# A change to a kernel

A Trainium2 kernel in raw Bass. Each change is traced through the code before it is run; then its result is given, and at the end why.

## The inputs

From the reference program:

~~~python
D_MODEL = 1024
BATCH = 1
SEQ = 512
DEPTH = 1
CHUNK = 64
Q_BLOCK = 128
D_FF = 2816
EPS = 1e-6
GLA_HEADS = 4
GLA_DK = 48
GLA_DV = 96
GLA_RANK = 16
GLA_GATE_NORM = 16.0
DIFF_HEADS = 4
DIFF_DQK = 48
DIFF_DV = 96
CONV_DIM = 256
CONV_WIDTH = 3
NUM_BUCKETS = 32
MAX_DISTANCE = 128
GLA_WIDTH = GLA_HEADS * GLA_DV
DIFF_WIDTH = DIFF_HEADS * DIFF_DV
MIX_WIDTH = GLA_WIDTH + DIFF_WIDTH + CONV_DIM
IN_SPLITS = (GLA_HEADS * GLA_DK, GLA_HEADS * GLA_DK, GLA_WIDTH, GLA_RANK, GLA_WIDTH,
             DIFF_HEADS * 2 * DIFF_DQK, DIFF_HEADS * 2 * DIFF_DQK, DIFF_WIDTH,
             CONV_DIM, CONV_DIM, CONV_DIM)
N_IN = 3088
kernel_name = "hybrid_gla_diffattn_shortconv_macaron"
_drawn_inputs = setup_inputs
def setup_inputs(seed: int = 0) -> dict:
    key = jax.random.key(seed)
    ks = jax.random.split(key, 32)
    f32 = jnp.float32
    def nrm(i, shape, scale):
        return jax.random.normal(ks[i], shape, f32) * scale
    def gain(i, shape):
        return 1.0 + 0.02 * jax.random.normal(ks[i], shape, f32)
    L = DEPTH
    return {
        "x": nrm(0, (BATCH, SEQ, D_MODEL), 1.0),
        "ffn1_norm": gain(1, (L, D_MODEL)),
        "ffn1_gate": nrm(2, (L, D_MODEL, D_FF), D_MODEL ** -0.5),
        "ffn1_up": nrm(3, (L, D_MODEL, D_FF), D_MODEL ** -0.5),
        "ffn1_down": nrm(4, (L, D_FF, D_MODEL), D_FF ** -0.5),
        "mix_norm": gain(5, (L, D_MODEL)),
        "w_in": nrm(6, (L, D_MODEL, N_IN), D_MODEL ** -0.5),
        "gla_gk_up": nrm(7, (L, GLA_RANK, GLA_HEADS * GLA_DK), GLA_RANK ** -0.5),
        "gla_gk_bias": nrm(8, (L, GLA_HEADS * GLA_DK), 0.1),
        "gla_norm": gain(9, (L, GLA_DV)),
        "diff_lambda_q1": nrm(10, (L, DIFF_DQK), 0.1),
        "diff_lambda_k1": nrm(11, (L, DIFF_DQK), 0.1),
        "diff_lambda_q2": nrm(12, (L, DIFF_DQK), 0.1),
        "diff_lambda_k2": nrm(13, (L, DIFF_DQK), 0.1),
        "diff_subln": gain(14, (L, DIFF_DV)),
        "rel_bias": nrm(15, (NUM_BUCKETS, DIFF_HEADS), 0.5),
        "conv_w": nrm(16, (L, CONV_WIDTH, CONV_DIM), CONV_WIDTH ** -0.5),
        "w_out": nrm(17, (L, MIX_WIDTH, D_MODEL), MIX_WIDTH ** -0.5),
        "ffn2_norm": gain(18, (L, D_MODEL)),
        "ffn2_gate": nrm(19, (L, D_MODEL, D_FF), D_MODEL ** -0.5),
        "ffn2_up": nrm(20, (L, D_MODEL, D_FF), D_MODEL ** -0.5),
        "ffn2_down": nrm(21, (L, D_FF, D_MODEL), D_FF ** -0.5),
        "final_norm": gain(22, (D_MODEL,)),
    }
def setup_inputs(seed=0):
    import zlib
    import numpy as np
    out = dict(_drawn_inputs(seed))
    spreads = {}
    factors = {'ffn1_norm': 4.591,
     'gla_gk_bias': 4.232,
     'gla_norm': 8.0,
     'diff_subln': 7.666,
     'ffn2_norm': 8.0,
     'final_norm': 2.822}
    for name, (base, spread) in spreads.items():
        noise = np.random.default_rng([zlib.crc32(name.encode()), seed]).standard_normal(out[name].shape)
        drawn = base * np.exp(spread * noise) if base else spread * noise
        out[name] = __import__('jax').numpy.asarray(drawn.astype(out[name].dtype))
    for name, factor in factors.items():
        out[name] = (out[name] * factor).astype(out[name].dtype)
    return out
~~~

## The kernel

This version passes the check below. Parts that the changes do not touch are left out, as marked.

~~~python
import math
from contextlib import ExitStack
import numpy as np
import concourse.bass as bass
from concourse import mybir
F32 = mybir.dt.float32
F32R = mybir.dt.float32r
U32 = mybir.dt.uint32
ACT = mybir.ActivationFunctionType
ALU = mybir.AluOpType
AX_X = mybir.AxisListType.X
P = 128
D = 1024
S = 512
FF = 2816
KT = D // P
FT = FF // P
# ... lines 18 to 27 left out
UPW = KT * P
NATW = 3 * GW
SLOTW = max(UPW, NATW)
# ... lines 31 to 34 left out
PLAIN = 4
FAST = FT - PLAIN
# ... lines 37 to 39 left out
PAIR_SLABS = 6
DOWN_SLABS = PAIR_SLABS * KT // 2
DOWN_BANKS = [(6, 2), (4, 5)]
PIECES = 4
PIECEW = UPW // PIECES
# ... lines 45 to 53 left out
DN1 = UP1 + 2 * PLAIN + FAST
MX = DN1 + DOWN_SLABS
WO = MX + NMIX
UP2 = WO + KT
DN2 = UP2 + 2 * PLAIN + FAST
END = DN2 + DOWN_SLABS
# ... lines 60 to 85 left out
def slab_width(s):
    if s < DN1 or WO <= s < DN2:
        return UPW
# ... lines 89 to 91 left out
    return UPW if kind[0] == "T" else kind[3] * GW
def down_tiles(d):
    q, i = divmod(d, PAIR_SLABS)
    if q == KT // 2 - 1:
        m, i = KT - 2 + i // 3, i % 3
        return [(m, kk) for kk in range(8 * i, min(8 * i + 8, FT))]
    return [(2 * q + b, kk) for kk in range(4 * i, min(4 * i + 4, FT)) for b in range(2)]
def build_layer(nc, xT, up_w, down_w, t_w, nat_w, out_w, gains, gk_up, gk_bias, gla_gain, diff_gain,
                lam_qk, rel_bias, conv_w, onehot, decay_mats, level_masks, ident_c, out):
    tvec = nc.dram_tensor("bias_by_distance", (HEADS * COPIES, 5 * P), F32, kind="Internal")
    with ExitStack() as ctx:
        def sb(name, shape, dt=F32, stack=ctx):
            return stack.enter_context(nc.sbuf_tensor(name, shape, dt))
        def sem(name):
            return ctx.enter_context(nc.semaphore(name))
        xg_hi = sb("xg_hi", [P, KT, S], F32R)
        xg_lo = sb("xg_lo", [P, KT, S], F32R)
        w_hi = sb("w_hi", [P, 2, SLOTW], F32R)
# ... lines 110 to 120 stand in the diff
            snap = sb("snap", [P, 3, HALF], stack=st)
            sq = sb("sq", [P, S], stack=st)
# ... lines 123 to 131 stand in the diff
        mixed_hi = sb("mixed_hi", [P, KT, S], F32R)
        mixed_lo = sb("mixed_lo", [P, KT, S], F32R)
        odiff = sb("odiff", [P, NB, GW])
        gqk = sb("gqk", [P, 4, S])
        gv = sb("gv", [P, NB, GW])
        ggate = sb("ggate", [P, NB, GW])
        dmat = sb("dmat", [P, 8, P], F32R)
        glog_hi = sb("glog_hi", [P, NB, 2 * P], F32R)
        glog_lo = sb("glog_lo", [P, NB, 2 * P], F32R)
        states = sb("states", [P, 2, NCHUNK - 1, 2 * DV])
        small = sb("small", [P, 160])
        with ExitStack() as st:
            dbias = sb("dbias", [P, HEADS, S], stack=st)
            dqk = sb("dqk", [P, 2, 2, S], stack=st)
            u = sb("u", [P, 3, 2, S], stack=st)
            pT = sb("pT", [P, 2, S], stack=st)
            dv = sb("dv", [P, NB, GW], stack=st)
        last_hi, last_lo = (t[:].rearrange("p k (m c) -> p (k m) c", c=P)[:, 0:FT, :] for t in (xg_hi, xg_lo))
# ... lines 150 to 157 left out
        raw = sb("raw", [P, 2, SLOTW])
# ... lines 159 to 174 left out
        tv_s, onehot_s = tv[:], tv[0:32]
        lamin = sb("lamin", [DK, 4])
        lamprod = sb("lamprod", [DK, 2])
        a_full = e_dec
        gv_flat = gv[:].rearrange("p b f -> p (b f)")
        dmat_in = gv_flat[:, 0:8 * P].rearrange("p (m t) -> p m t", t=P)
        bias_row, gkup = gv_flat[:, 8 * P:10 * P], gv_flat[:, 10 * P:12 * P]
        gate_tmp = ggate[:].rearrange("p b f -> p (b f)")[:, 0:NB * 2 * P]
        glog_flat = e_dec[:, 0:2, :].rearrange("p a s -> p (a s)")
        glog = glog_flat.rearrange("p (b f) -> p b f", f=2 * P)
        afull = a_full[:, 0:4, :].rearrange("p a (b t) -> p (a b) t", t=P)
        ps = ctx.enter_context(nc.psum_tensor("ps", [P, 8, S], F32))
        ps8 = ps[:, 4:6, :].rearrange("p a (m t) -> p (a m) t", t=P)
        STAT = 7
        start_sq = [sq_sum[:], gate_s[:, 0, :], gate_s[:, 1, :], h[:, FT - 2, :], h[:, FT - 1, :], sq[:], rinv[:],
                    h[:, FT - 3, :]]
        a1 = h[:, 8:12, :]
        s_raw = h[:, 12:20, :].rearrange("p (j a) s -> p j (a s)", a=2).rearrange("p j (q t) -> p j q t", t=HALF)
        h_hi = [h_hi_w[:, kk, :] for kk in (0, 1, 4, 5, 2, 3)] + [h_hi_s[:, kk, :] for kk in range(2 * KT)]
        A_BANK, B_BANK, C_BANK = (0, 1), (2, 3), (4, 5)
        first_slabs = [(first_raw[:], first_hi[:], first_lo[:]), (raw[:, 1, :], w_hi[:, 1, :], w_lo[:, 1, :])]
        x_loaded = [sem(f"x_loaded{k}") for k in range(KT)]
        start_loaded = sem("start_loaded")
        mix_loaded, masks_loaded = sem("mix_loaded"), sem("masks_loaded")
        bias_stored = sem("bias_stored")
        bias_loaded = sem("bias_loaded")
        raw_loaded = [sem("raw_loaded0"), sem("raw_loaded1")]
        piece_loaded = [sem(f"piece_loaded{q}") for q in range(PIECES)]
        piece_hi, piece_lo = sem("piece_hi"), sem("piece_lo")
        out_stored = sem("out_stored")
        consts_set = sem("consts_set")
        hi_ready, lo_ready, slab_used = sem("hi_ready"), sem("lo_ready"), sem("slab_used")
        x_updated, squared, sq_added = sem("x_updated"), sem("squared"), sem("sq_added")
        diag_ready, products_q_ready = sem("diag_ready"), sem("products_q_ready")
        glog_hi_ready, glog_lo_ready, dmat_ready = sem("glog_hi_ready"), sem("glog_lo_ready"), sem("dmat_ready")
        final_squared, xgain_ready = sem("final_squared"), sem("xgain_ready")
        start_squared = sem("start_squared")
# ... lines 212 to 216 left out
        m1_done, m3_done, m4_done, m5_done, m6_done, m7_done = (sem(f"m{i}_done") for i in (1, 3, 4, 5, 6, 7))
        snap_ready = [sem(f"snap{i}_ready") for i in range(3)]
        u_loaded = [sem("u_loaded0"), sem("u_loaded1")]
        ga_hi, gb_hi, gc_hi = sem("ga_hi"), sem("gb_hi"), sem("gc_hi")
        ga_lo, gb_lo, gc_lo = sem("ga_lo"), sem("gb_lo"), sem("gc_lo")
        t1_ready, t2_ready, t3_ready, t4_ready = (sem(f"t{i}_ready") for i in (1, 2, 3, 4))
        c11_added, c11_scaled, c21_scaled = sem("c11_added"), sem("c11_scaled"), sem("c21_scaled")
# ... lines 224 to 226 left out
        silu_done, h_ready = sem("silu_done"), sem("h_ready")
        h_hi_ready, h_lo_ready = sem("h_hi_ready"), sem("h_lo_ready")
# ... lines 229 to 241 left out
        mixT_ready, mix_hi_ready, mix_lo_ready = sem("mixT_ready"), sem("mix_hi_ready"), sem("mix_lo_ready")
        dve_result = sem("dve_result")
        block = ctx.enter_context(nc.Block())
        def level_bank(n):
            return 6 - 2 * (n % 7 // 2 % 2), n % 7 % 2 * NB * CHUNK
        def slot(s):
            return s % 2
        def loads(s):
            return 16 * (s // 2)
        @block.sync
        def _(sp):
            def load(s, src, n=0):
                if not (isinstance(n, int) and s + n < 3):
                    sp.wait_ge(lo_ready, n + (s - 1))
                w = slab_width(s)
                sp.dma_start(raw[:, slot(s), 0:w], src[:, 0:w]).then_inc(raw_loaded[slot(s)], 16)
# ... lines 258 to 264 stand in the diff
                    sp.wait_ge(gc_lo, v + (FAST * f - 1))
                sp.dma_start(raw_u[:, b, :], up_w[f, v + PLAIN, 1]).then_inc(u_loaded[b], 16)
            def load_ffn(f, up0, dn0):
                for m in range(2 if up0 == 0 else 0, PLAIN):
                    for half in range(2):
                        load(up0 + 2 * m + half, up_w[f, m, half])
                for b in range(2):
                    load_unit(f, up0, b, 0)
                with sp.Fori(1, FAST // 2) as i:
                    for b in range(2):
                        load_unit(f, up0, b, i)
                for d in range(DOWN_SLABS):
                    if d < 2:
                        sp.wait_ge(t4_ready, FAST * (f + 1) - 1 + d)
                    load(dn0 + d, down_w[f, d])
            for k in range(KT):
                sp.dma_start(x[:, k, :], xT[k]).then_inc(x_loaded[k], 16)
            load(2, up_w[0, 1, 0])
            for dst, src in ((ident[:], ident_c), (onehot_s, onehot), (relb[:], rel_bias), (lamin[:], lam_qk),
                             (convw[:], conv_w), (gla_g[:], gla_gain), (diff_g[:], diff_gain)):
                sp.dma_start(dst, src).then_inc(start_loaded, 16)
            load(3, up_w[0, 1, 1])
            load_ffn(0, UP1, DN1)
            for j, kind in enumerate(MIX):
                if kind[0] == "T":
                    load(MX + j, t_w[kind[1]])
                else:
                    load(MX + j, nat_w[kind[1], :, kind[2] * GW:(kind[2] + kind[3]) * GW])
                if j == 1:
                    sp.wait_ge(bias_stored, 16)
            with sp.Fori(0, KT // 2) as i:
                for half in range(2):
                    load(WO + half, out_w[2 * i + half], 2 * i)
            load_ffn(1, UP2, DN2)
            for c in range(2):
                for k in range(0, KT, 2):
                    on_dve, all_dve = sum(FINAL_ON_DVE[:k + 2]), sum(FINAL_ON_DVE)
                    sp.wait_ge(final_ready, c * all_dve + on_dve)
                    sp.wait_ge(pool_final, min(c * (KT - all_dve) + k + 2 - on_dve, 2 * (KT - all_dve)))
                    sp.dma_start(out[k:k + 2, :, half_tokens(c)].rearrange("k p s -> p k s"),
                                 x[:, k:k + 2, half_tokens(c)]).then_inc(out_stored, 16)
            sp.wait_ge(out_stored, 16 * KT)
        @block.gpsimd
        def _(pool):
            def square_tile(phase, k):
                n = KT * phase
                if isinstance(k, int) and k == 0:
# ... lines 312 to 328 left out
            def sums(f, up0, b, i):
                v = 2 * i + b
                s = up0 + 2 * PLAIN + b
                pool.wait_ge(raw_loaded[slot(s)], 16 * i + loads(s))
                pool.wait_ge(u_loaded[b], 16 * i + 16 * (FAST // 2 * f + 1))
                if not (isinstance(i, int) and v + f == 0):
                    pool.wait_ge(ga_lo, v + FAST * f)
                pool.tensor_tensor(t_raw[:, T1, :], raw[:, slot(s), 0:HW], raw_u[:, b, 0:HW], ALU.add)\
                    .then_inc(t1_ready, 1)
                if not (isinstance(i, int) and v + f == 0):
                    pool.wait_ge(gb_lo, v + FAST * f)
                pool.tensor_tensor(t_raw[:, T3, :], raw_u[:, b, 0:HW], raw_u[:, b, HW:UPW], ALU.add)\
# ... lines 341 to 352 left out
            pool.wait_ge(slab_used, MX)
# ... lines 354 to 379 left out
        def _(pe):
# ... lines 381 to 386 left out
            def part(s, lo, hi):
                return w_hi[:, slot(s), lo:hi], w_lo[:, slot(s), lo:hi]
# ... lines 389 to 411 left out
            def first_pair():
                for k in range(KT):
                    q, rest = divmod(k, KT // PIECES)
# ... lines 415 to 420 left out
                    for s, (_, hi, lo) in enumerate(first_slabs):
# ... lines 422 to 424 left out
                        if k == KT - 1:
                            last.then_inc(slab_used, 1)
# ... lines 427 to 436 left out
            def ffn_up(f, up0):
                phase = 2 * f
                def pair(m):
                    b = m % 2
                    first = m == 0
                    if m + f >= 2:
                        pe.wait_ge(gate_scaled, PLAIN * f + m - 1)
                        pe.wait_ge(h_ready, FT * f + m - 1)
                    g = up0 + 2 * m
                    last = product(g, b, KT * phase if first else None)
                    last.then_inc(slab_used, 1)
# ... lines 448 to 451 left out
                    last.then_inc(slab_used, 1)
# ... lines 453 to 464 left out
                def m1_m2(i, b):
                    v = 2 * i + b
                    s = up0 + 2 * PLAIN + b
                    g_hi, g_lo = w_hi[:, slot(s), :], w_lo[:, slot(s), :]
                    if isinstance(i, int) and i == 0:
                        pe.wait_ge(gate_scaled, PLAIN * f + PLAIN - 1 + b)
# ... lines 471 to 473 left out
                    blocks(A_BANK[b], x_block(0, 0), g_hi[:, 0:HW], g_lo[:, 0:HW], True).then_inc(m1_done, 1)
                    if not (isinstance(i, int) and i == 0):
                        pe.wait_ge(c11_added, v + (FAST * f - 1))
                    blocks(C_BANK[b], x_block(HK, 0), g_hi[:, HW:UPW], g_lo[:, HW:UPW], True)\
                        .then_inc(slab_used, 1)
                def m4_m3(i, b):
# ... lines 480 to 482 left out
                    blocks(A_BANK[b], x_block(HK, 1), sum_hi[:, T4, :], sum_lo[:, T4, :], False)\
# ... lines 484 to 487 left out
                def m6_m5_m7(i, b):
                    v = 2 * i + b
                    if isinstance(i, int) and v == 0:
                        pe.wait_ge(s_lo_ready, HK * (f + 1))
                    pe.wait_ge(ga_lo, v + (FAST * f + 1))
                    pe.wait_ge(snap_ready[0], v + (FAST * f + 1))
                    blocks(A_BANK[b], s_block(S2), sum_hi[:, T2, :], sum_lo[:, T2, :], False)\
                        .then_inc(m6_done, 1)
                    if isinstance(i, int) and i == 0:
                        pe.wait_ge(h_ready, FT * f + PLAIN - 1 + b)
# ... lines 498 to 501 left out
                    pe.wait_ge(gb_lo, v + (FAST * f + 1))
                    pe.wait_ge(snap_ready[1], v + (FAST * f + 1))
                    blocks(A_BANK[b], s_block(S3), sum_hi[:, T3, :], sum_lo[:, T3, :], False)\
# ... lines 505 to 509 left out
                for m in range(1, PLAIN):
# ... lines 511 to 528 left out
            def ffn_down(f, dn0):
# ... lines 530 to 532 left out
                for d in range(DOWN_SLABS - 3 * f):
                    q = d // PAIR_SLABS
                    if d % PAIR_SLABS == 0:
                        if q == 0:
                            pe.wait_ge(c12_done, FAST * (f + 1) - 1)
                        elif q == 1:
                            pe.wait_ge(c11_added, FAST * (f + 1))
# ... lines 540 to 542 left out
                    for i, (m, kk) in enumerate(down_tiles(d)):
                        if q == 0 and m == 0:
                            pe.wait_ge(h_lo_ready, FT * f + kk + 1)
                        last = three(ps[:, DOWN_BANKS[q % 2][m % 2], :], part(dn0 + d, i * P, (i + 1) * P),
                                     (h_hi[kk], h_lo[:, kk, :]), kk == 0, kk == FT - 1)
                    last.then_inc(slab_used, 1)
                if f:
                    last_tile(dn0 + DOWN_SLABS - 3)
# ... lines 551 to 564 left out
            def last_tile(s):
                pe.wait_ge(c21_scaled, 2 * FAST)
                for c in range(2):
                    t = half_tokens(c)
                    for kk in range(FT):
# ... lines 570 to 575 left out
                        last = three(ps[:, HALF_BANK[c], 0:HALF], (last_hi[:, kk, :], last_lo[:, kk, :]),
                                     (h_hi[kk][:, t], h_lo[:, kk, t]), kk == 0, kk == FT - 1)
# ... lines 578 to 585 left out
            def attention_scores(n):
                h, i = divmod(n, NB)
# ... lines 588 to 605 left out
            def attention_values(n):
                h, i = divmod(n, NB)
# ... lines 608 to 746 left out
            for j, kind in enumerate(MIX):
# ... lines 748 to 751 left out
                if kind[0] == "T":
# ... lines 753 to 762 left out
                    last.then_inc(slab_used, 1)
                else:
# ... lines 765 to 778 left out
                    last.then_inc(slab_used, 1)
# ... lines 780 to 785 left out
            def out_tile(m, b, n, first=False):
# ... lines 787 to 792 left out
                    last = three(ps[:, 2 + b, :], part(s, k * P, (k + 1) * P), (mixed_hi[:, k, :], mixed_lo[:, k, :]),
                                 q == 0, q == KT - 1)
                last.then_inc(slab_used, 1)
            for b in range(2):
                out_tile(b, b, 0, b == 0)
            with pe.Fori(1, KT // 2) as i:
                for b in range(2):
                    out_tile(2 * i + b, b, 2 * i)
            ffn_up(1, UP2)
            ffn_down(1, DN2)
        @block.scalar
        def _(act):
            act.dma_start(gain[:], gains).then_inc(gain_loaded, 16)
            for q in range(PIECES):
                for s, (first, _, _) in enumerate(first_slabs):
                    act.dma_start(first[:, piece(q)], up_w[0, 0, s][:, piece(q)]).then_inc(piece_loaded[q], 16)
# ... lines 809 to 816 stand in the diff
                if isinstance(s, int) and isinstance(n, int) and s >= END - 3:
                    k = KT * (s - (END - 3))
                    dst = last_hi[:, k:k + w // P, :].rearrange("p k c -> p (k c)")
                act.activation(dst, raw[:, slot(s), 0:w], ACT.Copy).then_inc(hi_ready, 1)
            def operand_hi(phase, k, gi):
                act.activation(xg_hi[:, k, :], x[:, k, :], ACT.Copy, scale=gain[:, gi, bass.ds(k, 1)])\
                    .then_inc(xg_hi_ready, 1)
            def final_square(k):
                act.wait_ge(sq_added, 3 * KT + k)
                act.activation(sq[:], x[:, k, :], ACT.Square).then_inc(final_squared, 1)
                act.wait_ge(final_squared, k + 1)
                act.activation(x[:, k, :], x[:, k, :], ACT.Copy, scale=gain[:, 3, bass.ds(k, 1)])\
                    .then_inc(xgain_ready, 1)
            def last_square(c):
                t, bank = half_tokens(c), LAST_STAT[c]
                act.wait_ge(x_updated, 3 * KT + c)
# ... lines 833 to 850 left out
            def ffn_up(f, up0):
                gi = 2 * f
                def pair(m):
                    s = up0 + 2 * m
                    if m + f:
                        split_hi(s + 2)
                    if m == 0:
                        if f == 0:
                            split_hi(s + 3)
                        root(2 * f)
                        if f:
                            split_hi(s + 3)
                        copy_rms(2 * f)
                    act.wait_ge(gate_scaled, PLAIN * f + m + 1)
                    act.activation(gate_s[:, m % 2, :], gate_s[:, m % 2, :], ACT.Silu).then_inc(silu_done, 1)
                    if m and m < PLAIN - 1:
                        split_hi(s + 3)
                    if m == 0:
# ... lines 869 to 875 stand in the diff
                    if m == PLAIN - 1:
                        ga(0, 0)
                        gb(0, 0)
                def ga(i, b):
                    v = 2 * i + b
                    act.wait_ge(t2_ready, v + (FAST * f + 1))
                    if not (isinstance(i, int) and v + f == 0):
                        act.wait_ge(m5_done, v + FAST * f)
                    act.activation(sum_hi[:, GA, :], t_raw[:, GA, :], ACT.Copy).then_inc(ga_hi, 1)
                def gb(i, b):
                    v = 2 * i + b
                    act.wait_ge(t3_ready, v + (FAST * f + 1))
                    if not (isinstance(i, int) and v + f == 0):
                        act.wait_ge(m7_done, v + FAST * f)
                    act.activation(sum_hi[:, GB, :], t_raw[:, GB, :], ACT.Copy).then_inc(gb_hi, 1)
                def take(q, i, b, bank, done, used):
                    v = 2 * i + b
                    act.wait_ge(done, v + (FAST * f + 1))
                    if not (isinstance(i, int) and v + f == 0):
                        act.wait_ge(used, v + FAST * f)
                    act.activation(snap[:, q, :], ps[:, bank[b], 0:HALF], ACT.Copy).then_inc(snap_ready[q], 1)
                def silu(i, b):
                    v = 2 * i + b
                    act.wait_ge(c11_scaled, v + (FAST * f + 1))
                    act.wait_ge(c21_scaled, v + (FAST * f + 1))
                    act.activation(gate_s[:, b, :], gate_s[:, b, :], ACT.Silu).then_inc(silu_done, 1)
                def unit(i, b, prev):
                    v = 2 * i + b
                    s = up0 + 2 * PLAIN + b
# ... lines 905 to 915 stand in the diff
                    act.wait_ge(t4_ready, v + (FAST * f + 1))
                    act.activation(sum_hi[:, GC, :], raw_u[:, b, :].rearrange("p (a c) -> p a c", a=2), ACT.Copy)\
                        .then_inc(gc_hi, 1)
                    take(1, i, b, A_BANK, m6_done, c12_done)
                    if not (isinstance(i, int) and v == FAST - 1):
                        ga(*((i, 1) if b == 0 else (i + 1, 0)))
                for m in range(PLAIN):
                    pair(m)
                    if f == 0 and m == 2:
                        act.wait_ge(start_mm, 1)
                        act.activation(lam[:, 0:2], ps[:, 7, 0:2], ACT.Exp, scale=float(D)).then_inc(start_act, 1)
                unit(0, 0, None)
                unit(0, 1, (0, 0))
                with act.Fori(1, FAST // 2 - 1) as i:
                    unit(i, 0, (i - 1, 1))
                    unit(i, 1, (i, 0))
                last = FAST // 2 - 1
                unit(last, 0, (last - 1, 1))
                unit(last, 1, (last, 0))
                take(2, last, 1, A_BANK, m7_done, c22_done)
            def split_h(f, kk):
# ... lines 937 to 943 stand in the diff
                    act.wait_ge(m3_done, FAST * (f + 1))
                act.wait_ge(h_ready, FT * f + kk + 1)
                act.activation(h_hi[kk], h[:, kk, :], ACT.Copy).then_inc(h_hi_ready, 1)
            def ffn_down(f, dn0, gi):
                phase = 2 * f + 1
                def operand(m):
                    act.wait_ge(x_updated, KT * (phase - 1) + m + 1)
                    if gi is None:
                        final_square(m)
                    else:
                        operand_hi(phase, m, gi)
                split_h(f, 0)
                split_h(f, 1)
                act.wait_ge(c21_scaled, FAST * (f + 1))
                act.activation(gate_s[:, 1, :], gate_s[:, 1, :], ACT.Silu).then_inc(silu_done, 1)
                split_hi(dn0 + 1)
                for kk in range(2, 6):
                    split_h(f, kk)
                split_hi(dn0 + 2)
                for kk in range(6, 12):
                    split_h(f, kk)
                split_hi(dn0 + 3)
                for kk in range(12, 17):
                    split_h(f, kk)
                split_hi(dn0 + 4)
                for kk in range(17, FT):
# ... lines 970 to 983 stand in the diff
                else:
                    operand(KT - 1)
            act.wait_ge(consts_set, 3)
            load_sqrt_table()
            act.wait_ge(gain_loaded, 16)
            for k in range(KT):
                q, rest = divmod(k, KT // PIECES)
                act.wait_ge(x_loaded[k], 16)
                operand_hi(0, k, 0)
                if rest == 0:
                    act.wait_ge(piece_loaded[q], 32)
                    for first, hi, _ in first_slabs:
                        act.activation(hi[:, piece(q)], first[:, piece(q)], ACT.Copy)\
                            .then_inc(piece_hi if q < PIECES - 1 else hi_ready, 1)
            split_hi(2)
# ... lines 999 to 1004 left out
            def attention_copies(n):
# ... lines 1006 to 1012 left out
                if 0 <= m < UNITS and n != UNITS:
                    h, i = divmod(m, NB)
# ... lines 1015 to 1090 left out
            for j, kind in enumerate(MIX):
                side(hook(j, 0))
                if kind[0] == "N" and kind[2] + kind[3] == KT:
                    act.wait_ge(slab_used, MX + j + 1)
# ... lines 1095 to 1107 left out
            def out_tile(i, b):
                m = 2 * i + b
                if isinstance(i, int) and m >= KT - 2:
# ... lines 1111 to 1126 left out
        def _(dve):
# ... lines 1128 to 1132 left out
            def split_lo(s, n=0):
                if isinstance(s, int) and s >= END:
                    return
                dve.wait_ge(hi_ready, n + (s + 1))
                w = slab_width(s)
                lo, hi = w_lo[:, slot(s), 0:w], w_hi[:, slot(s), 0:w]
                if isinstance(s, int) and isinstance(n, int) and s >= END - 3:
                    k = KT * (s - (END - 3))
                    lo, hi = (t[:, k:k + w // P, :].rearrange("p k c -> p (k c)") for t in (last_lo, last_hi))
                dve.tensor_tensor(lo, raw[:, slot(s), 0:w], hi, ALU.subtract).then_inc(lo_ready, 1)
# ... lines 1143 to 1146 left out
            def final_sum(k):
                dve.wait_ge(final_squared, k + 1)
                if isinstance(k, int) and k == 0:
# ... lines 1150 to 1161 left out
            def ffn_up(f, up0):
# ... lines 1163 to 1170 left out
                    dve.scalar_tensor_tensor(s_raw[:, :, S2, :], s_raw[:, :, S1, :], -1.0, a1[:, :, 0:HALF],
                                             ALU.mult, ALU.subtract).then_inc(s_diff, 1)
                    dve.wait_ge(s_diff, (HK + 1) * (f + 1))
                    for j in range(HK):
                        dve.scalar_tensor_tensor(s_raw[:, j, S4, :], x[:, HK + j, 0:HALF],
                                                 neg_gain[:, gi, HK + j:HK + j + 1], s_raw[:, j, S2, :],
                                                 ALU.mult, ALU.subtract).then_inc(s_made, 1)
                def pair(m):
                    b = m % 2
                    s = up0 + 2 * m
                    if m == 0:
                        split_lo(s + (2 if f else 3))
                        invert(2 * f)
                        if f:
                            split_lo(s + 3)
# ... lines 1186 to 1197 stand in the diff
                    dve.wait_ge(silu_done, FT * f + m + 1)
                    dve.tensor_tensor(h[:, m, :], gate_s[:, b, :], ps[:, 2 + b, :], ALU.mult).then_inc(h_ready, 1)
                    if m and m < PLAIN - 1:
                        split_lo(s + 3)
                    if m == 1:
                        s_operands()
                    if m == 2:
                        for j in range(HK):
                            dve.wait_ge(s_hi_ready, HK * f + j + 1)
                            dve.tensor_tensor(s_lo[:, j, :, :], s_raw[:, j, :, :], s_hi[:, j, :, :], ALU.subtract)\
                                .then_inc(s_lo_ready, 1)
                def t2(i, b):
                    v = 2 * i + b
                    dve.wait_ge(t1_ready, v + (FAST * f + 1))
                    dve.tensor_tensor(t_raw[:, T2, :], t_raw[:, T1, :], raw_u[:, b, HW:UPW], ALU.add)\
                        .then_inc(t2_ready, 1)
                def t4(i, b):
# ... lines 1215 to 1217 left out
                    dve.tensor_tensor(raw_u[:, b, 0:HW], t_raw[:, T2, :], raw[:, slot(up0 + 2 * PLAIN + b), HW:UPW],
                                      ALU.add).then_inc(t4_ready, 1)
                def ga(i, b):
                    dve.wait_ge(ga_hi, 2 * i + b + (FAST * f + 1))
                    dve.tensor_tensor(sum_lo[:, GA, :], t_raw[:, GA, :], sum_hi[:, GA, :], ALU.subtract)\
                        .then_inc(ga_lo, 1)
                def gb(i, b):
                    dve.wait_ge(gb_hi, 2 * i + b + (FAST * f + 1))
                    dve.tensor_tensor(sum_lo[:, GB, :], t_raw[:, GB, :], sum_hi[:, GB, :], ALU.subtract)\
                        .then_inc(gb_lo, 1)
                def gc(i, b):
                    dve.wait_ge(gc_hi, 2 * i + b + (FAST * f + 1))
                    dve.tensor_tensor(sum_lo[:, GC, :], raw_u[:, b, :].rearrange("p (a c) -> p a c", a=2),
                                      sum_hi[:, GC, :], ALU.subtract).then_inc(gc_lo, 1)
                def c22(i, b):
                    v = 2 * i + b
                    dve.wait_ge(snap_ready[2], v + (FAST * f + 1))
                    dve.scalar_tensor_tensor(h[:, PLAIN + v, HALF:S], ps[:, B_BANK[b], 0:HALF], -1.0, snap[:, 2, :],
                                             ALU.mult, ALU.subtract).then_inc(c22_done, 1)
                def c21(i, b):
                    v = 2 * i + b
                    dve.wait_ge(m4_done, v + (FAST * f + 1))
                    dve.tensor_tensor(gate_s[:, b, HALF:S], ps[:, A_BANK[b], 0:HALF], rinv[:, HALF:S], ALU.mult)\
                        .then_inc(c21_scaled, 1)
                def c12(i, b):
                    v = 2 * i + b
                    dve.wait_ge(m3_done, v + (FAST * f + 1))
                    dve.scalar_tensor_tensor(h[:, PLAIN + v, 0:HALF], ps[:, B_BANK[b], 0:HALF], -1.0, snap[:, 1, :],
                                             ALU.mult, ALU.subtract).then_inc(c12_done, 1)
                def gated(i, b):
                    v = 2 * i + b
                    dve.wait_ge(c12_done, v + (FAST * f + 1))
                    dve.wait_ge(c22_done, v + (FAST * f + 1))
                    dve.wait_ge(silu_done, v + (FT * f + PLAIN + 1))
                    dve.tensor_tensor(h[:, PLAIN + v, :], h[:, PLAIN + v, :], gate_s[:, b, :], ALU.mult)\
                        .then_inc(h_ready, 1)
                def unit(i, b, prev, following):
                    v = 2 * i + b
                    s = up0 + 2 * PLAIN + b
                    if prev:
# ... lines 1258 to 1263 stand in the diff
                        .then_inc(c11_added, 1)
                    if following:
                        t2(*following)
                    dve.wait_ge(c11_added, v + (FAST * f + 1))
                    dve.tensor_tensor(gate_s[:, b, 0:HALF], gate_s[:, b, 0:HALF], rinv[:, 0:HALF], ALU.mult)\
                        .then_inc(c11_scaled, 1)
# ... lines 1270 to 1284 stand in the diff
                unit(0, 1, (0, 0), (1, 0))
                if f == 0:
                    start()
                with dve.Fori(1, FAST // 2 - 1) as i:
                    unit(i, 0, (i - 1, 1), (i, 1))
                    unit(i, 1, (i, 0), (i + 1, 0))
                last = FAST // 2 - 1
                unit(last, 0, (last - 1, 1), (last, 1))
                unit(last, 1, (last, 0), None)
                c22(last, 1)
                split_h(f, 0)
                split_h(f, 1)
                c21(last, 1)
                c12(last, 1)
                split_lo(up0 + 2 * PLAIN + FAST + 1)
                gated(last, 1)
            def split_h(f, kk):
                dve.wait_ge(h_hi_ready, FT * f + kk + 1)
                dve.tensor_tensor(h_lo[:, kk, :], h[:, kk, :], h_hi[kk], ALU.subtract).then_inc(h_lo_ready, 1)
# ... lines 1304 to 1306 left out
            def ffn_down(f, dn0, gi):
                phase = 2 * f + 1
                def tile(m, used):
                    q, b = divmod(m, 2)
                    dve.wait_ge(slab_used, dn0 + used)
                    dve.scalar_tensor_tensor(gate_s[:, b, :], ps[:, DOWN_BANKS[q % 2][b], :], 0.5, rinv[:],
                                             ALU.mult, ALU.mult).then_inc(down_scaled, 1)
                    dve.wait_ge(down_scaled, KT * f + m + 1)
                    dve.tensor_tensor(x[:, m, :], x[:, m, :], gate_s[:, b, :], ALU.add).then_inc(x_updated, 1)
                    if gi is None:
                        final_sum(m)
                    else:
                        operand_lo(phase, m, gi)
                for kk in range(2, 6):
                    split_h(f, kk)
                split_lo(dn0 + 2)
                for kk in range(6, 12):
                    split_h(f, kk)
                split_lo(dn0 + 3)
                for kk in range(12, 17):
                    split_h(f, kk)
                split_lo(dn0 + 4)
# ... lines 1329 to 1342 stand in the diff
                else:
                    tile(KT - 1, DOWN_SLABS)
            def last_half(c):
                t = half_tokens(c)
                dve.wait_ge(last_done, c + 1)
                dve.scalar_tensor_tensor(gate_s[:, 0, t], ps[:, HALF_BANK[c], 0:HALF], 0.5, rinv[:, t],
                                         ALU.mult, ALU.mult).then_inc(down_scaled, 1)
                dve.wait_ge(down_scaled, 2 * KT + c)
                dve.tensor_tensor(x[:, KT - 1, t], x[:, KT - 1, t], gate_s[:, 0, t], ALU.add).then_inc(x_updated, 1)
                dve.wait_ge(rms_ready, 4 + c)
                b = slice(half_blocks(c)[0], half_blocks(c)[-1] + 1)
                result(dve.reciprocal(rnat[:, b], rnat[:, b]))
                for b in half_blocks(c):
                    last = dve.tensor_scalar(rinv[:, b * P:(b + 1) * P], ident[:], rnat[:, b:b + 1], float(D),
                                             ALU.mult, ALU.mult)
# ... lines 1358 to 1363 left out
            for k in range(KT):
                q, rest = divmod(k, KT // PIECES)
# ... lines 1366 to 1374 left out
            split_lo(2)
# ... lines 1376 to 1396 left out
            def copy_tile(t, j):
# ... lines 1398 to 1406 left out
                dve.wait_ge(slab_used, MX + j + 1)
# ... lines 1408 to 1412 left out
            def attention_max(n):
                h, i = divmod(n, NB)
# ... lines 1415 to 1575 left out
            for j, kind in enumerate(MIX):
                for half in range(2):
# ... lines 1578 to 1585 left out
                    if half:
                        split_lo(MX + j + 2)
# ... lines 1588 to 1598 left out
            def out_tile(i, b):
                m = 2 * i + b
                if isinstance(i, int) and m >= KT - 2:
                    split_lo(WO + m + 2)
                else:
                    split_lo(WO + b + 2, 2 * i)
                dve.wait_ge(slab_used, 2 * i + (WO + b + 1))
# ... lines 1606 to 1645 left out
def kernel(**inputs):
# ... lines 1647 to 1649 left out
    def up_slabs(gate, up):
        both = np.stack([gate, up]).reshape(2, KT, P, FT, P)
        return both.transpose(3, 0, 2, 1, 4).reshape(FT, 2, P, UPW)
    def down_slabs(w):
        t = w.reshape(FT, P, KT, P)
        out = np.zeros((DOWN_SLABS, P, UPW), w.dtype)
        for d in range(DOWN_SLABS):
# ... lines 1657 to 1659 left out
    def tile_slabs(w):
        n = w.shape[1] // P
        return w.reshape(KT, P, n, P).transpose(2, 1, 0, 3).reshape(n, P, UPW)
# ... lines 1663 to 1678 left out
    gains = np.stack([a[n].reshape(KT, P) for n, _ in order]).transpose(2, 0, 1)
    arrays = {
        "xT": a["x"][0].T.reshape(KT, P, S),
        "up_w": np.stack([up_slabs(a[f"ffn{i}_gate"][0], a[f"ffn{i}_up"][0]) for i in (1, 2)]),
        "down_w": np.stack([down_slabs(a[f"ffn{i}_down"][0]) for i in (1, 2)]),
        "t_w": tile_slabs(np.concatenate(cols, 1)),
        "nat_w": np.stack([w.reshape(KT, P, GW).transpose(1, 0, 2).reshape(P, KT * GW) for w in (dvw, gv, gg)]),
# ... lines 1686 to 1691 left out
        "lam_qk": np.stack([a[f"diff_lambda_{n}"][0] for n in ("q1", "k1", "q2", "k2")], 1),
# ... lines 1693 to 1706 left out
~~~

## The check

Each version is built for the chip and then run in the instruction-level simulator with its race detector on. The run must end, and the outputs must be finite and agree with the reference within bounds. A version can fail by a data race, a semaphore race, a deadlock, NaN or inf, wrong values, a read of memory that it has not written, or a refusal by the build. The simulator fills memory that was never written with NaN and refuses most reads of bytes that still belong to an earlier tile. The race detector takes semaphore waits and drains, with what follows from them, as order. Queue order serves between TensorE's matmuls and transposes, except in the row-tile case below; on another engine it does not order a compute instruction's write after an earlier compute instruction's read, whatever the distance. It also counts as data races, when nothing orders them, two engines on one PSUM bank and 32-partition quadrant, reads included; two matmuls from different row tiles of one tiling mode into one bank and quadrant; and two Pool instructions in which different Q7 cores both read or both write the same 16 partitions, the cores being counted from each operand's start partition. A wait on an engine's compute instruction covers its earlier compute instructions. Most reads of SBUF or PSUM bytes last written under another tensor's name are refused, padding included.

## Change 1, to the kernel above

~~~diff
--- before.py
+++ after.py
@@ -110,11 +110,12 @@
         w_lo = sb("w_lo", [P, 2, SLOTW], F32R)
         with ExitStack() as st:
             h = sb("h", [P, FT, S], stack=st)
+            sb("offset_of_s", [P, 48], stack=st)
             s_hi = sb("s_hi", [P, HK, 4, HALF], F32R, stack=st)
             s_lo = sb("s_lo", [P, HK, 4, HALF], F32R, stack=st)
             raw_u = sb("raw_u", [P, 2, UPW], stack=st)
             t_raw = sb("t_raw", [P, 3, HW], stack=st)
-            sb("offset_of_sums", [P, 208], stack=st)
+            sb("offset_of_sums", [P, 16], stack=st)
             sum_hi = sb("sum_hi", [P, 5, HW], F32R, stack=st)
             sum_lo = sb("sum_lo", [P, 5, HW], F32R, stack=st)
             gate_s = sb("gate_s", [P, 2, S], stack=st)
@@ -123,9 +124,10 @@
         with ExitStack() as st:
             h_lo = sb("h_lo", [P, FT, S], F32R, stack=st)
             h_hi_s = sb("h_hi_s", [P, 2 * KT, S], F32R, stack=st)
+            sb("offset_of_h_hi_w", [P, 64], stack=st)
             h_hi_w = sb("h_hi_w", [P, FT - 2 * KT, S], F32R, stack=st)
         with ExitStack() as st:
-            sb("below_first", [P, FT + 2 * KT, S], stack=st)
+            sb("below_first", [P, (FT + 2 * KT) * S + 64], stack=st)
             first_raw = sb("first_raw", [P, UPW], stack=st)
             first_hi = sb("first_hi", [P, UPW], F32R, stack=st)
             first_lo = sb("first_lo", [P, UPW], F32R, stack=st)
@@ -258,7 +260,11 @@
             def load_unit(f, up0, b, i):
                 v = 2 * i + b
                 s = up0 + 2 * PLAIN + b
-                load(s, up_w[f, v + PLAIN, 0], 2 * i)
+                if isinstance(i, int) and i == 0:
+                    load(s, up_w[f, v + PLAIN, 0], 0)
+                else:
+                    sp.wait_ge(t4_ready, v + (FAST * f - 1))
+                    sp.dma_start(raw[:, b, 0:UPW], up_w[f, v + PLAIN, 0]).then_inc(raw_loaded[b], 16)
                 if isinstance(i, int) and i == 0:
                     sp.wait_ge(slab_used, up0 + 2)
                 else:
@@ -809,8 +815,8 @@
             def split_hi(s, n=0):
                 if isinstance(s, int) and s >= END:
                     return
-                if not (isinstance(n, int) and s + n < 3):
-                    act.wait_ge(slab_used, n + (min(s, END - 2) - 1))
+                if not (isinstance(n, int) and (s + n < 3 or s >= END - 3)):
+                    act.wait_ge(slab_used, n + (s - 1))
                 act.wait_ge(raw_loaded[slot(s)], 8 * n + loads(s))
                 w = slab_width(s)
                 dst = w_hi[:, slot(s), 0:w]
@@ -869,7 +875,7 @@
                         for j in range(HK):
                             act.activation(a1[:, j, :], x[:, j, :], ACT.Copy, scale=gain[:, gi, j:j + 1])\
                                 .then_inc(a1_ready, 1)
-                    if m == 1:
+                    if m == 2:
                         act.wait_ge(s_made, HK * (f + 1))
                         for j in range(HK):
                             act.activation(s_hi[:, j, :, :], s_raw[:, j, :, :], ACT.Copy).then_inc(s_hi_ready, 1)
@@ -905,11 +911,11 @@
                     if prev:
                         take(2, *prev, A_BANK, m7_done, c22_done)
                         gb(i, b)
-                    take(0, i, b, A_BANK, m1_done, c11_added)
                     if prev and isinstance(i, int) and v == FAST - 1:
                         split_hi(s + 2 * i + 1)
                     else:
                         split_hi(s + 1, 2 * i)
+                    take(0, i, b, A_BANK, m1_done, c11_added)
                     if prev:
                         silu(*prev)
                         act.wait_ge(m3_done, v + FAST * f)
@@ -937,7 +943,7 @@
                 if kk == 0:
                     act.wait_ge(gc_lo, FAST * (f + 1) - 1)
                 if kk == 2:
-                    act.wait_ge(ga_lo, FAST * (f + 1))
+                    act.wait_ge(gb_lo, FAST * (f + 1))
                 if kk == 4:
                     act.wait_ge(gc_lo, FAST * (f + 1))
                 if kk == 6:
@@ -970,14 +976,13 @@
                     split_h(f, kk)
                 load_sqrt_table()
                 for d in range(3, DOWN_SLABS):
+                    q, i = divmod(d, PAIR_SLABS)
+                    if q == KT // 2 - 1 and i == 4:
+                        operand(KT - 2)
                     if dn0 + d + 2 < dn0 + DOWN_SLABS or gi is not None:
                         split_hi(dn0 + d + 2)
-                    q, i = divmod(d, PAIR_SLABS)
-                    if q and q < KT // 2 and i == 1:
-                        operand(2 * q - 2)
-                        operand(2 * q - 1)
-                    if q == KT // 2 - 1 and i == 4:
-                        operand(KT - 2)
+                    if q and i in (1, 2):
+                        operand(2 * q - 3 + i)
                 if gi is None:
                     for c in range(2):
                         last_square(c)
@@ -1186,12 +1191,11 @@
                         dve.wait_ge(rinv_ready, 2 * f + 1)
                     dve.wait_ge(slab_used, s + 1)
                     dve.tensor_tensor(gate_s[:, b, :], ps[:, b, :], rinv[:], ALU.mult).then_inc(gate_scaled, 1)
+                    if m:
+                        split_lo(s + 2)
                     if m == PLAIN - 1:
                         t2(0, 0)
                         t4(0, 0)
-                    if m:
-                        split_lo(s + 2)
-                    if m == PLAIN - 1:
                         ga(0, 0)
                         gb(0, 0)
                     dve.wait_ge(slab_used, s + 2)
@@ -1258,6 +1262,11 @@
                         c22(*prev)
                         ga(i, b)
                         gb(i, b)
+                    if following:
+                        split_lo(s + 1, 2 * i)
+                    else:
+                        split_lo(s + 2 * i + 1)
+                    dve.wait_ge(h_ready, v + (FT * f + PLAIN - 1))
                     dve.wait_ge(snap_ready[0], v + (FAST * f + 1))
                     dve.wait_ge(slab_used, 2 * i + (s + 1))
                     dve.tensor_tensor(gate_s[:, b, 0:HALF], ps[:, C_BANK[b], 0:HALF], snap[:, 0, :], ALU.add)\
@@ -1270,15 +1279,11 @@
                     if prev:
                         c21(*prev)
                         c12(*prev)
-                    gc(i, b)
                     if following:
                         t4(*following)
+                    gc(i, b)
                     if prev:
                         gated(*prev)
-                    if following:
-                        split_lo(s + 1, 2 * i)
-                    else:
-                        split_lo(s + 2 * i + 1)
                 for m in range(PLAIN):
                     pair(m)
                 unit(0, 0, None, (0, 1))
@@ -1329,14 +1334,13 @@
                 for kk in range(17, FT):
                     split_h(f, kk)
                 for d in range(3, DOWN_SLABS):
+                    q, i = divmod(d, PAIR_SLABS)
+                    if q == KT // 2 - 1 and i == 4:
+                        tile(KT - 2, DOWN_SLABS - 3)
                     if dn0 + d + 2 < dn0 + DOWN_SLABS or gi is not None:
                         split_lo(dn0 + d + 2)
-                    q, i = divmod(d, PAIR_SLABS)
-                    if q and q < KT // 2 and i == 1:
-                        tile(2 * q - 2, PAIR_SLABS * q)
-                        tile(2 * q - 1, PAIR_SLABS * q)
-                    if q == KT // 2 - 1 and i == 4:
-                        tile(KT - 2, DOWN_SLABS - 3)
+                    if q and i in (1, 2):
+                        tile(2 * q - 3 + i, PAIR_SLABS * q)
                 if gi is None:
                     for c in range(2):
                         last_half(c)
~~~

### Trace

1. The hunks, in order.
 - (a) Pads: `offset_of_s` [P,48] is new, `offset_of_sums` goes 208 to 16, `offset_of_h_hi_w` [P,64] is new, and `below_first` becomes `(FT + 2 * KT) * S + 64` wide.
 - (b) SP `load_unit`: for i>0 the raw load waits on `t4_ready` in place of `lo_ready`.
 - (c) ACT `split_hi`: the `slab_used` wait is dropped for s >= END-3, and the `min` goes.
 - (d) ACT `pair`: the `s_hi` copies move from m==1 to m==2.
 - (e) ACT `unit`: `split_hi` goes ahead of `take(0)`.
 - (f) ACT `split_h` kk==2: waits on `gb_lo` instead of `ga_lo`.
 - (g) ACT `ffn_down`: operand order.
 - (h) DVE `pair`: `split_lo(s+2)` goes ahead of t2/t4.
 - (i) DVE `unit`: `split_lo` moves early, with a new `h_ready` wait; t4 goes before gc.
 - (j) DVE `ffn_down`: tile order.

2. Pads. In the h stack, `offset_of_s` adds 192 bytes below s_hi, raw_u and t_raw, and `offset_of_sums` removes 768, so sum_hi and later names shift by 192-768 = -576 bytes. snap and sq therefore shift by -576. In the h_lo stack, h_hi_w moves up by 256 bytes. `below_first` holds (22+16)*512+64 floats, the same 256-byte shift, so first_raw still starts level with h_hi_w. Which buffers overlap h_lo/h_hi_s/h_hi_w is needed for (f).

3. Byte map, relative to the stack base, in floats, with HK = KT/2 = 4 and HALF = 256. HW = UPW/2 = 512.
 - h: 22*512 = 11264. Pad to 11312. s_hi: 4*4*256 = 4096, to 15408. s_lo to 19504. raw_u: 2*1024, to 21552. t_raw: 1536, to 23088. Pad to 23104. sum_hi: 2560, to 25664. sum_lo to 28224. gate_s 1024, to 29248. snap 768, to 30016. sq to 30528.
 - Second stack, if it starts at the same base: h_lo 0..11264 would alias h itself, and `split_h` reads h while writing h_lo[kk], same index, yet h is also multiplied later. h_lo[kk] overwrites h[kk] in place by the subtract, which has its hi already. That is consistent, as `h_hi[kk]` is read by the same instruction.
 - h_hi_s: 11264..19456 (16 tiles), over the pad, s_hi and s_lo. Its end 19456 is below 19504, the end of s_lo.
 - Pad to 19520. h_hi_w: 6 tiles, 19520..22592: tile 0 is 19520-20032, tile 1 20032-20544, tile 2 20544-21056, tile 3 21056-21568, tile 4 21568-22080, tile 5 22080-22592.
 - `raw_u`: b=0 is 19504-20528, b=1 20528-21552. t_raw: three HW parts, 21552-22064, 22064-22576, 22576-23088.

4. Order of use: h_hi = w[0],w[1],w[4],w[5],w[2],w[3], then h_hi_s.
 - kk=0,1 take 19520-20544: raw_u b=0, and 16 floats of raw_u b=1 (20528-20544). Does kk=1 harm raw_u b=1 while the last unit still reads it? raw_u[:,1] as GC (raw_u viewed whole) is read by gc of the last unit, v=17, and `split_h(0)` and `(1)` wait only for `gc_lo` >= FAST*(f+1)-1 = 17, which is unit 16.
 - Tile 1 runs 20032..20544 and raw_u b=1 starts at 20528, so the overlap is 16 floats, if the bases agree. In the old layout raw_u started 48 lower: 19456, b=1 at 20480; h_hi_w at 19456 gave tile 1 = 19968-20480, exactly b=0. Now raw_u is +48 and h_hi_w +64, a relative slip of 16 floats. That looks suspicious, so ACT's order is needed.

5. ACT order: `unit(last, 1)` issues gc_hi for v=17 (reading raw_u b=1), then `take(1)`, then `take(2,last)`, then `ffn_down` does `split_h(f,0)`, `split_h(f,1)`. The hi copy is ahead of them on ACT. DVE: `unit(last,1)` runs gc (gc_lo 18) after `c11_scaled`, then c22, `split_h(0)`. `split_h(1)` on ACT waits gc_lo >= 17 (kk==0) and `h_ready >= FT*f + 2`, early. Further waits on ACT before it: `take(2,last,1)` waits `m7_done` >= 18. PE's m7 of v=17 needs the GC sums (sum_lo GC).

6. Does m7 need GC? M7's operand is the remaining product; `m6_m5_m7` waits ga_lo, then gb_lo for m6 and S3; lines 505 to 509 are left out. Winograd sums use T1..T4 with GA = (T1,T2) or so, GB (T3), GC (T4 and one more). `sum_hi[:, T4, :]` is used by `m4_m3` on A_BANK. `raw_u[:, b, 0:HW]` receives T4 in t4, and gc splits raw_u whole as two parts, so T4 and the raw second half U22 belong to GC. The PE order m1_m2, m6_m5_m7, m4_m3 is likely, as on DVE `c22` (m7) precedes `c21` (m4) and `c12` (m3). So m7 does not take T4, and m5 uses T1 in GA (`ga` waits m5_done). `gb` waits m7_done, so m7 reads GB. Hence `m7_done` 18 does not imply gc_lo 18 by need of data.

7. DVE's order, however, may imply it. `take(2,last)` waits m7_done and `c22_done >= 17`, with c22 of unit 16 early in `unit(last,1)`, before gc. m7 of v=17 waits ga_lo/gb_lo 18, and in DVE `unit(last,1)` ga and gb are issued before gc. `snap_ready[0]` and `[1]` are ACT: `take(1)` of v=17 comes after `gc_hi`. m7 writes B_BANK or A_BANK (`take(2, A_BANK, m7_done)`) and m6 is taken from A_BANK by snap 1; `m5` writes B_BANK. PE waits for B_BANK: `h_ready` >= FT*f+PLAIN-1+b only at i=0, otherwise lines 498 to 501, unseen, about c12 of v-2. None reaches gc(17), as gc stands after c21/c12(16) and t4 on DVE.

8. Did other waits cover the difference? `split_h` tile 1 wants only gc_lo 17, and kk==2 wants gb_lo 18, kk==4 gc_lo 18: these mark the intended map, where tiles w[4],w[5] (kk 2,3) lie over t_raw and w[2],w[3] (kk 4,5) over raw_u b=1. The 18 gate for raw_u b=1 is therefore at kk==4, and kk==1 now reaches 16 floats into it. Under a common base, ACT's write at kk=1 against DVE's read in gc(17) has no order.

9. Is the common base real? `below_first` of FT+2*KT rows plus 64 matches h_lo + h_hi_s + pad, so the stacks share a base. Sizes with rounding: are allocations possibly rounded? All pads are multiples of 64 bytes (48 floats 192 B, 64 floats 256 B, 16 floats 64 B). If each tensor is rounded to 32 or 64 bytes, the map of step 3 stands.
 The old map: raw_u at 19456, t_raw 21504-23040, w at 19456; tile 4 = 21504. It aligned exactly. The new map's slip of 16 floats is odd for a deliberate author. Should `offset_of_s` 48 be rounded up to 64 floats (256 B), raw_u would align with h_hi_w, and `offset_of_sums` 16 as well to 64. The pads 48 and 64 differing suggests either that or bank-placement intent.

10. Correction on kk=2,3 under the slip: tile 4 (21568-22080) spans t_raw part 0 and 16 floats of part 1; tile 5 (22080-22592) spans part 1 and 16 floats of part 2. Old kk==2 waited ga_lo, covering the GA parts; new waits gb_lo, covering the third part as well. So the gate was moved because tile 5 now reaches GB by 16 floats. The author's map is thus the slipped one, and no rounding hides it. For the same reason tile 3 (21056-21568) reaches t_raw, gated by gc 18 later. Tile 1's 16 floats in raw_u b=1 got no changed gate.

11. Is gc(17) ordered some other way before kk==1? `gb_lo`/`gc_lo` waits sit at kk 2 and 4. ACT's `h_ready >= FT*f+2` is early. ACT's silu in `unit(last,1)` is of v=16: `c21_scaled` 17, emitted on DVE in `unit(last,1)` before c12 and gc. ACT waits m3_done and t4_ready 18 (t4(17) was issued in the previous unit). Nothing awaits gc(17). SP and Pool also touch raw_u b=1, only earlier.

12. The remaining hunks. (b) t4 reads raw, but lo of the slab: `split_lo` now precedes t4 of the same slab, so `t4_ready` v-1 covers hi and lo reads. (c) last_hi lies in xg, freed by the `m3_done` wait in `split_h` at kk==6. (h), (i): DVE waits `slab_used`/hi as before; ACT's `split_hi(s+1)` moved likewise before `take(0)`, and its wait is slab_used of the previous slab, so no cycle shows. (d) `s_lo` at m==2 follows s_hi; consistent. (g), (j) tile i=1,2 both wait slab PAIR_SLABS*q; banks are gated by unseen PE lines 540 to 542.

13. Weighing: the likeliest fault is ACT's write of `h_hi[1]` (19968+64.. to 20544) over the first 16 floats of raw_u b=1, against DVE's `gc(last,1)` read, unordered. A race detector flags it whatever the timing. The forecast is a data race; the doubt is the allocator's base and the unseen lines.

Verdict before the run: it fails with a data race (chance of passing: 30 in 100).

### Result

The version failed with a data race.

~~~text
RaceCondition: Single-core race (core 0)
WRITE(h_hi_w) without proper synchronization with prior op READ(raw_u) which is DVE instruction #276, but this WRITE is only synchronized with DVE instructions through #275.
Prior Instruction I-6201 : DVE TensorTensor wait:S[gc_hi]>=18 out=[dt.float32r@sum_lo_set+1536:[[2560, 128], [1, 1024]]] in=[dt.float32@raw_u_set+1024:[[2048, 128], [1, 1024]], dt.float32r@sum_hi_set+1536:[[2560, 128], [1, 1024]]] op=AluOpType.subtract  update:S[gc_lo]++1
Current Instruction I-4930 : ACT Activation wait:S[h_ready]>=2 out=[dt.float32r@h_hi_w_set+512:[[3072, 128], [1, 512]]] in=[dt.float32@h_set+512:[[11264, 128], [1, 512]], 0, 1, 0] func=ActivationFunctionType.Copy  update:S[h_hi_ready]++1
~~~

## Trying a fix

Steps 4 and 8 found this: `h_hi_w_set+512`, gated by `h_ready` >= 2, overlaps 16 floats of `raw_u_set+1024`, which DVE #276 (`gc_hi` >= 18) reads. ACT needs `gc_lo` 18 before kk == 1, not kk == 4; moving that wait keeps the new pads.

~~~diff
--- before.py
+++ after.py
@@ -945,5 +945,5 @@
                 if kk == 2:
                     act.wait_ge(gb_lo, FAST * (f + 1))
-                if kk == 4:
+                if kk == 1:
                     act.wait_ge(gc_lo, FAST * (f + 1))
                 if kk == 6:
~~~

The wait puts the tile 1 write after gc of unit 17 and still covers tiles 2 and 3. DVE issues that gc before any `split_h`, and its `gc_hi` comes earlier on ACT, so no cycle appears. The `gb_lo` wait still covers tile 5. No space total moves. The remaining risk is a second fault in the shifted buffers or the reordered down tiles, whose left-out waits cannot be checked; a pass is more likely. Chance of passing: 80 in 100.

The patched version failed with a data race.

~~~text
RaceCondition: Single-core race (core 0)
WRITE(raw) without proper synchronization with prior op WRITE(raw) that updates raw_loaded0 to 752, but this WRITE only waited on raw_loaded0 >= 736. Both are SDMA packets (numbered per (queue, engine) ring, over the whole run, in the order their producers registered them): prior is packets on HWDGE queue of SP (qSPDynamicHW) engines 0,1,2,3,4,5,6,7,8,9,10,11,12,13,14,15 (#126 on engine 0); current is packets on HWDGE queue of SP (qSPDynamicHW) engines 0,1,2,3,4,5,6,7,8,9,10,11,12,13,14,15 (#128 on engine 0): same ring (engine 0), but no packet from #126 up to (not including) #128 carries DMB  [cut]
[cut]
~~~

### A second try, on top of the first

The first race is gone; another that it hid now shows. Slab 94 takes `raw_loaded0` to 752, since `loads(94)` is 16 * 47. Packets #126 and #128, with one between, fit unit 1's raw load, its `raw_u` load and unit 2's raw load, so likely `UP2` is 85 and unit 0 is slab 93. That makes `slot(s)` 1 for b == 0 and 0 for b == 1. The changed line writes `raw[:, b, 0:UPW]` and raises `raw_loaded[b]`, so unit 2 lands in slot 0 over slab 94. Its `t4_ready` wait for 19 reaches only unit 0, which read slot 1. In the first FFN b and slot agree. Every other printed access uses `slot(s)`, so this load must too; the `t4_ready` wait stays.

~~~diff
--- before.py
+++ after.py
@@ -265,5 +265,5 @@
                 else:
                     sp.wait_ge(t4_ready, v + (FAST * f - 1))
-                    sp.dma_start(raw[:, b, 0:UPW], up_w[f, v + PLAIN, 0]).then_inc(raw_loaded[b], 16)
+                    sp.dma_start(raw[:, slot(s), 0:UPW], up_w[f, v + PLAIN, 0]).then_inc(raw_loaded[slot(s)], 16)
                 if isinstance(i, int) and i == 0:
                     sp.wait_ge(slab_used, up0 + 2)
~~~

With `slot(s)`, unit v overwrites unit v-2, whose `t4` follows the raw load, the high copy and the low subtract, so both the write and the semaphore count are ordered. Pool and ACT again wait on the slot that was filled. The remaining risk lies in the second FFN's later part, which this race hid: the last three slabs lost their `slab_used` wait and the tiles moved. Printed waits there appear sufficient, so a pass is likely. Chance of passing: 88 in 100.

The patched version passed the check.

The pass confirms both patches in the simulator's check, not on a chip. Each cures its fault. ACT's copy for kk 1 gives up overlap with `gc(last, 1)`, and the `gb_lo` wait at kk==2 adds nothing, since DVE issues `gb` before `gc`. `UP2` 85 was a guess at left-out lines; the pass fits an odd base. "Every other printed access uses `slot(s)`" is false: `first_slabs` names `raw[:, 1, :]`. No hunk is proven alone.

## Why change 1 failed

The first rule is the message's: a write needs a wait that covers the other engine's earlier read. Before the change `offset_of_s` and `offset_of_h_hi_w` were absent, and tile 1 ended at 20480, exactly where `raw_u[:, 1, :]` began, so the wait for `gc_lo` 17 was enough. The change moved `raw_u` up by 48 floats and `h_hi_w` by 64, so tile 1 now ends 16 floats inside `raw_u[:, 1, :]`, which `gc` of unit 17 still reads.

The second fault came from hunk (b). Its rule is also the message's: a DMA write over a slot needs a wait that covers the earlier DMA write there, and here the wait for unit 0, in the other slot, did not reach unit 1's load. Until then `load(s, ..., 2 * i)` protected the line: it chose `slot(s)` itself, and its `lo_ready` wait covered that slot's last slab.

The Trainium skill's architecture page calls unsynchronised access by independent engines a real hazard, so a chip could compute a wrong `sum_lo`; not run.

The trace in hindsight. The first fault was reached correctly: steps 3 and 4 decided it with the 16-float slip, and steps 5, 8 and 11 with the missing wait for `gc_lo` 18. The second was missed. Step 12 passed hunk (b) without asking whether `b` is `slot(s)`; its claim that `t4_ready` v-1 covers the earlier reads fails in the second FFN, where the load filled the other unit's slot.

Step 4 is false in "tile 1 = 19968-20480, exactly b=0": the old b=0 was 19456 to 20480, which tiles 0 and 1 fill together. The finding does not depend on it. Step 5 is false where it ends "PE's m7 of v=17 needs the GC sums": had m7 waited for them, `take(2, last, 1)` would have ordered the write, and step 6 rightly withdraws it.

The first result settles step 9's doubt about base and rounding as far as this overlap goes, and step 7's about left-out lines giving an order. Step 6's sum layout was partly a guess, and step 12 also leaned on unseen PE lines and waits. The patched version's pass shows no further fault there under the check.

To carry over. When padding shifts tensors that share memory in different scopes by different amounts, recompute every tile's byte range against the other scope's buffers, and check that the waits before each tile's write, with what follows from them, cover the earlier accesses to every buffer it now touches, even by a few floats. When a load helper is written out by hand, keep its slot expression: a loop index stands for the slot only where the base is even.
